# A change to a kernel

A Trainium2 kernel in raw Bass. Each change is traced through the code before it is run; then its result is given, and at the end why.

## The inputs

From the reference program:

~~~python
D_MODEL = 1024
BATCH = 1
SEQ = 512
DEPTH = 2
CHUNK = 64
N_MIXERS = 2
HEAD_SIZE = 64
N_HEADS = D_MODEL // HEAD_SIZE
D_FF = 4 * D_MODEL
CONV_WIDTH = 3
D_DECAY_LORA = 64
D_AAA_LORA = 64
D_MV_LORA = 32
D_GATE_LORA = 160
N_CONV_LAYERS = (DEPTH + 1) // 2
N_RWKV_LAYERS = DEPTH // 2
N_VRES = max(N_RWKV_LAYERS - 1, 0)
N_MOD = 6
NORM_EPS = 1e-6
GN_EPS = 64e-5
DEPTH_2 = 1
N_MEM = 256
RET_HEADS = 4
RET_DV = D_MODEL // 2 // RET_HEADS
RET_DK = RET_DV // 2
RET_QK_W = RET_HEADS * RET_DK
RET_V_W = RET_HEADS * RET_DV
DIFF_HEADS = 4
DIFF_DH = D_MODEL // 2 // DIFF_HEADS // 2
DIFF_DV = 2 * DIFF_DH
DIFF_QK_W = DIFF_HEADS * 2 * DIFF_DH
DIFF_V_W = DIFF_HEADS * DIFF_DV
MIX_W = RET_V_W + DIFF_V_W
IN_COLS = 2 * RET_QK_W + 2 * RET_V_W + 2 * DIFF_QK_W + DIFF_V_W
XATTN_HEADS = 4
XATTN_DH = D_MODEL // XATTN_HEADS
D_FF_2 = ((8 * D_MODEL // 3 + 127) // 128) * 128
RET_CHUNK = 128
Q_BLOCK = 128
ROPE_BASE = 10000.0
EPS = 1e-6
_drawn_inputs = setup_inputs
def setup_inputs(seed=0):
    out = dict(first_inputs(seed))
    for name, value in second_inputs(seed + 1).items():
        if name != "x":
            out[name + "_2"] = value
    return out
def setup_inputs(seed=0):
    import zlib
    import numpy as np
    out = dict(_drawn_inputs(seed))
    spreads = {}
    factors = {'rw_w1': 8.0,
     'rw_w2': 8.0,
     'rw_a0': 6.881,
     'rw_a1': 6.792,
     'rw_a2': 6.791,
     'rw_k_k': 2.892,
     'rw_ln_w': 6.559,
     'rw_ln_b': 8.0,
     'ffn1_norm_2': 6.202,
     'mix_norm_2': 3.218,
     'ret_out_norm_2': 8.0,
     'diff_lq1_2': 4.721,
     'diff_lk1_2': 8.0,
     'diff_out_norm_2': 25.355,
     'xattn_norm_2': 8.0,
     'mem_norm_2': 8.0,
     'ffn2_norm_2': 21.338,
     'final_norm_2': 8.016}
    for name, (base, spread) in spreads.items():
        noise = np.random.default_rng([zlib.crc32(name.encode()), seed]).standard_normal(out[name].shape)
        drawn = base * np.exp(spread * noise) if base else spread * noise
        out[name] = __import__('jax').numpy.asarray(drawn.astype(out[name].dtype))
    for name, factor in factors.items():
        out[name] = (out[name] * factor).astype(out[name].dtype)
    return out
~~~

## The kernel

This version passes the check below. Parts that the changes do not touch are left out, as marked.

~~~python
from contextlib import ExitStack
import math
from concourse import mybir
F32 = mybir.dt.float32
F32R = mybir.dt.float32r
U32 = mybir.dt.uint32
ALU = mybir.AluOpType
ACT = mybir.ActivationFunctionType
AX = mybir.AxisListType.X
MUL, ADD, SUB, MAXO = ALU.mult, ALU.add, ALU.subtract, ALU.max
VECS = ["g00", "g01", "g10", "g11", "final_g", "cw0", "cw1", "cw2",
        "mu0", "mu1", "mu2", "mu3", "mu4", "mu5", "w0", "a0", "k_k", "k_a", "r_k", "ln_w", "ln_b",
# ... lines 13 to 30 left out
DEPTH_K = {n: kc for n, _, _, kc in PROJ}
# ... lines 32 to 34 left out
    for name, kind, nb, kc in PROJ:
# ... lines 36 to 40 left out
WANT = pieces()
FIRST = {}
# ... lines 43 to 46 left out
HALT = FIRST["gw2"]
# ... lines 48 to 54 left out
        _, kind, a, k0, n = WANT[u]
# ... lines 56 to 71 left out
    def up(self, sem, *events, by=1):
        self.count[sem] += by
        for e in events:
            self.value[e] = (self.sems[sem], self.count[sem])
        return self.sems[sem], by
    def at(self, *event):
        return self.value[event] if self.counted else (None, 0)
# ... lines 79 to 82 left out
    def wait_ge(self, sem, value):
        if self.eng is not None and self.passed.get(sem.name, 0) < value:
            self.passed[sem.name] = value
            self.eng.wait_ge(sem, value)
class Counted:
    def then_inc(self, sem, by):
        return self
# ... lines 90 to 94 left out
class Banks:
    def __init__(self):
        self.place = {}
        self.again()
    def again(self):
        self.turn = 0
        self.before = {}
        self.held = set()
    def take(self, key, hold=False):
        while self.turn in self.held:
            self.turn = (self.turn + 1) % 8
        b = self.turn
        self.turn = (b + 1) % 8
        if hold:
            self.held.add(b)
        earlier, self.before[b], self.place[key] = self.before.get(b), key, b
        return b, earlier
    def take_two(self, key, hold=False):
# ... lines 113 to 115 left out
        self.turn = (b + 2) % 8
        earlier = [self.before[i] for i in (b, b + 1) if i in self.before]
        self.before[b] = self.before[b + 1] = key
        self.place[key] = b
# ... lines 120 to 122 left out
    def release(self, key, n=1):
        for i in range(n):
            self.held.discard(self.place[key] + i)
# ... lines 126 to 135 left out
def key_order():
    at = [[] for _ in range(25)]
# ... lines 138 to 147 left out
    for hf, i in enumerate([10, 14]):
# ... lines 149 to 151 left out
        for f in range(4):
            at[i + 2 + f].append(("spread", 4 * hf + f))
            at[i + 3 + f].append(("unit", 4 * hf + f))
# ... lines 155 to 195 stand in the diff
SCAN = scan_order()
ITEMS = [(h, q) for h in range(4) for q in range(4)]
# ... lines 198 to 207 left out
    at = [[] for _ in range(30)]
# ... lines 209 to 236 left out
    at[18] = [("out", 0), ("out", 1)] + at[18] + [("out", 2)] + [("spread", "diff", hh) for hh in range(3)]
# ... lines 238 to 248 left out
ATTENTION = attention_order()
XSCORE = [2, 2, 3, 3, 4, 4, 5, 5, 6, 6, 7, 7, 8, 8, 9, 9]
def memory_order():
    at = [[] for _ in range(20)]
# ... lines 253 to 263 left out
MEMORY = memory_order()
RESIDUAL = {"cw_out": ("x0", "c", "m0"), "mw2_0a": ("c", "c2", None), "mw2_0b": ("c2", "r", "r"),
# ... lines 266 to 271 left out
def build(nc, D, out):
    ctx = ExitStack()
    with ctx:
        def sb(name, shape, dt=F32):
# ... lines 276 to 282 left out
        S = Signals({n: ctx.enter_context(nc.semaphore("s_" + n)) for n in names})
        B = Banks()
        ps = ctx.enter_context(nc.psum_tensor("ps", [128, 8, 512], F32))
# ... lines 286 to 289 left out
        bones = sb("bones", [128, 128])
        cen = sb("cen", [128, 128])
        ones = sb("ones", [128, 128])
        negm = sb("negm", [128, 128])
        msk = sb("msk", [128, 480])
# ... lines 295 to 308 left out
        RG = SQ + 8192
        WK = RG + 40960
        def at_(name, off, shape, dt=F32):
            return nc.alloc_sbuf_tensor_at(name, shape, dt, offset=off)
        sqa = at_("sqa", SQ, [128, 4, 512])
        sqt = [sqa[:, 0], sqa[:, 1]]
# ... lines 315 to 331 left out
        LR = at_("LR", WK + 16416, [128, 2, 8, 512])
        VY = at_("VY", WK + 49184, [128, 2, 8, 512])
        KVA = at_("KVA", WK + 81952, [128, 3, 8, 512])
# ... lines 335 to 338 left out
        nb_ = at_("nb", RG, [128, 9728])
# ... lines 340 to 355 left out
        L, R = LR[:, 0], LR[:, 1]
        K, V, A = KVA[:, 0], KVA[:, 1], KVA[:, 2]
# ... lines 358 to 365 left out
        pr = [tmp_[:, i] for i in range(4)] + [T2[:, 0], T2[:, 1], GH[:, 0], GH[:, 1]]
        cmask = T2[:, 0]
# ... lines 368 to 377 stand in the diff
        Tb = [XF[:, 1024 * i:1024 * i + 1024] for i in range(3)]
# ... lines 379 to 388 stand in the diff
        gsq = sqa[:, 0:2].rearrange("p a (f t) -> p (a f) t", t=128)
        pair = lambda c: YT[:, :, 128 * c:128 * c + 128]
        c64 = lambda x: x.rearrange("p (c t) -> p c t", t=64)
        by64 = lambda x: x.rearrange("p (n t) -> p n t", t=64)
        jf = lambda x: x.rearrange("p (j f t) -> p j f t", j=2, f=4)
        fj = lambda x: x.rearrange("p (f j t) -> p j f t", j=2, f=4)
        half = lambda u: slice(64 * u, 64 * u + 64)
        P = lambda k: Pq[:, k]
# ... lines 397 to 415 left out
        def gate(name, m):
# ... lines 417 to 420 left out
        def taken(*key):
            return ps[:, B.place[key]]
        def taken_two(*key):
            return ps[:, B.place[key]:B.place[key] + 2]
        def odd(x, n):
            return x.rearrange("p (n two b) -> p n two b", two=2, b=n)[:, :, 1]
        def pe_program(pe, on):
            def bank(*key, hold=False):
                b, earlier = B.take(key, hold)
                if earlier is not None:
                    on.wait_ge(*S.at("free", *earlier))
                return ps[:, b]
            def bank_two(*key, hold=False):
                b, earlier = B.take_two(key, hold)
                for x in earlier:
                    on.wait_ge(*S.at("free", *x))
                return ps[:, b:b + 2]
# ... lines 438 to 444 left out
            def spread(tag, col=0):
# ... lines 446 to 451 left out
            def norm(tag):
# ... lines 453 to 478 left out
            def turn(o, x, events, sem, cols=4):
                for j in range(cols):
                    t = pe.transpose(o[:, 128 * j:128 * j + 128], x(j), ident[:, :])
                t.then_inc(*S.up(sem, *events))
# ... lines 483 to 540 left out
            def ready(c, f):
                on.wait_ge(*S.at("l", f))
# ... lines 543 to 551 stand in the diff
                if part in ("pa", "pk"):
                    o, x = bank_two(part, c, hf), A if part == "pa" else K
                    for i, f in enumerate(fs):
                        ready(c, f)
                        for u in range(2):
                            for p in range(2):
                                t = pe.matmul(o[half(u), p, 128 * i:128 * i + 128], x[half(p), f, tokens(u)], LR[half(p), :, f, tokens(u)],
# ... lines 559 to 571 stand in the diff
                    for i, f in enumerate(fs):
                        on.wait_ge(*S.at("VT", f))
                        for p in range(2):
                            for u in range(2):
                                n = 256 * p + 64 * i
                                t = pe.matmul(o[u][half(u), n:n + 64], Mak[half(u), n:n + 64], VT[half(u), c, 128 * f + 64 * p:128 * f + 64 * p + 64],
                                              start=True, stop=True)
                    t.then_inc(*S.up("mm_scan", ("full", "w", c, hf, 0), ("full", "w", c, hf, 1)))
                    turned(c, hf, -1)
# ... lines 581 to 608 stand in the diff
                on.wait_ge(*S.at("T", c, hf, lv))
                turn(o, lambda i: T[:, 128 * i:128 * i + 128], [("full", "tt", c, hf, lv)], "mm_scan")
            def through(c, u, part):
                cc = 2 * c + u
# ... lines 613 to 623 stand in the diff
                    for f in range(8):
                        for p in range(2):
# ... lines 626 to 631 stand in the diff
                        for hf in range(2):
                            on.wait_ge(*S.at("w", c, hf, u))
                            on.wait_ge(*S.at("T", c, hf, 4))
                        if cc:
                            on.wait_ge(*S.at("wk", cc, p))
                        for f in range(8):
                            n = 128 * f + 64 * p
# ... lines 639 to 674 stand in the diff
                    on.wait_ge(*S.at("gsq", c))
                    for f in range(8):
                        t = pe.matmul(o[:, 2 * f:2 * f + 2], gsq[:, f], bones[:, 0:128:64], start=True, stop=True)
                    t.then_inc(*S.up("mm_scan", ("full", "gsum", c)))
                if part == "spread":
                    o = taken_two("gn", c) if c == 3 else bank_two("gn", c)
                    on.wait_ge(*S.at("grec", c))
                    for f in range(8):
                        for p in range(2):
                            n = 16 * c + 2 * f + p
                            t = pe.matmul(o[half(p), f // 4, 128 * (f % 4):128 * (f % 4) + 128], ur[:, n:n + 1].to_broadcast([128, 64]),
                                          ident[:, :], start=True, stop=True)
                    t.then_inc(*S.up("mm_scan", ("full", "gn", c)))
                    if c == 3:
# ... lines 689 to 695 stand in the diff
                    on.wait_ge(*S.at("lo", u + k))
                    on.wait_ge(*S.at("ghlo", k))
                    s, w = SLOT[u + k], slice(128 * m, 128 * m + 128)
# ... lines 699 to 702 left out
            for x in SCAN:
                if x[0] == "norm":
# ... lines 705 to 725 stand in the diff
                    through(*x[1:])
            for m in range(8):
                B.release(("gw2", m))
# ... lines 729 to 849 left out
            def attend_in(first):
                def mid(i, place, places):
                    if i >= first and i - first + (18 if first == 0 else 0) < len(ATTENTION):
                        row = ATTENTION[i - first + (18 if first == 0 else 0)]
# ... lines 854 to 892 left out
            def recall_in(first):
                def mid(i, place, places):
                    row = MEMORY[first + i]
# ... lines 896 to 904 left out
        def act_program(act, on):
            weights = [0]
            warmed = [0]
            def ahead(u, limit):
                while weights[0] < min(u + AHEAD + 1, limit):
                    v = weights[0]
                    weights[0] += 1
                    if v in WHOLE:
                        continue
                    n = 128 * WANT[v][4]
                    on.wait_ge(*S.at("raw", v))
# ... lines 916 to 922 stand in the diff
                        on.wait_ge(*S.at("full", "ys", 7))
                    act.activation(WHs[:, SLOT[v], 0:n], raw_[:, v % NRAW, 0:n], ACT.Copy).then_inc(*S.up("w_hi", ("hi", v)))
# ... lines 925 to 940 left out
            def root(tag):
# ... lines 942 to 945 left out
            def spread(tag, o=rstd):
                on.wait_ge(*S.at("full", "rb", tag))
                act.activation(o, taken("rb", tag), ACT.Copy).then_inc(*S.up("a_norm", ("rstd", tag), ("free", "rb", tag)))
            def norm(tag):
# ... lines 950 to 962 left out
            def residual(name):
                def evac(m):
                    _, to, tag = RESIDUAL[name]
# ... lines 966 to 1123 left out
            def moved(dst, src, *key, event):
                on.wait_ge(*S.at("full", *key))
                act.activation(dst, src, ACT.Copy).then_inc(*S.up("a_scan", event, ("free", *key)))
            def group(c, hf, part):
                g = 2 * c + hf
                if part == "w":
# ... lines 1130 to 1152 stand in the diff
                                       ACT.Copy).then_inc(*S.up("a_scan", ("ys", cc), ("free", "ys", cc, p)))
            def group_norm(c, part):
                if part == "squares":
                    if c:
                        on.wait_ge(*S.at("full", "gsum", c - 1))
                    else:
                        on.wait_ge(*S.at("full", "bonus", 7))
# ... lines 1160 to 1165 left out
            for x in SCAN:
                if x[0] == "norm":
                    group_norm(*x[1:])
                if x == ("gate_in",):
                    on.wait_ge(*S.at("Y", 2, 1))
# ... lines 1171 to 1192 stand in the diff
            mlp(1)
# ... lines 1194 to 1368 left out
        def dve_program(dve, on):
            weights = [0]
            ada_next = [16]
            def ahead(u, limit):
                while weights[0] < min(u + AHEAD + 1, limit):
                    v = weights[0]
                    weights[0] += 1
                    if v in POOLED or v in WHOLE:
                        continue
                    s, n = SLOT[v], 128 * WANT[v][4]
                    on.wait_ge(*S.at("hi", v))
                    dve.tensor_tensor(WLs[:, s, 0:n], raw_[:, v % NRAW, 0:n], WHs[:, s, 0:n].bitcast(F32),
                                      SUB).then_inc(*S.up("w_lo", ("lo", v)))
# ... lines 1382 to 1628 left out
                            dve.tensor_scalar(u, taken("sums", f)[:, 0:32], 1e-24, None, MAXO).then_inc(*S.up("v_mix", ("mx", f), ("free", "sums", f)))
# ... lines 1630 to 1639 left out
            def receptance(m):
                on.wait_ge(*S.at("full", "wr", m))
                on.wait_ge(*S.at("e", m))
                dve.tensor_tensor(R[:, m], taken("wr", m), X[:, m], MUL).then_inc(*S.up("v_mix", ("R", m), ("free", "wr", m)))
            dense("wk", None, keys)
            dense("wr", receptance, lambda i: keys(i + 12))
            on.wait_ge(*S.at("fc", 7))
# ... lines 1647 to 1653 stand in the diff
                    near, far = o[:, :, :, 0], o[:, :, :, 1]
                    if part == "pa":
                        on.wait_ge(*S.at("R", 7))
                        dve.tensor_tensor(fj(T), near, m1, MUL).then_inc(*S.up("v_scan", ("T0", c, hf)))
                        dve.tensor_tensor(jf(units(Mbrb[c % 3], hf)), far, mR, MUL).then_inc(*S.up("v_scan", ("br", c, hf), ("free", "pa", c, hf)))
# ... lines 1659 to 1684 stand in the diff
                if part == "ls" and cc:
                    for hf in range(2):
                        on.wait_ge(*S.at("w", c, hf, u))
                    for p in range(2):
                        on.wait_ge(*S.at("full", "ls", cc, p))
                        dst = Wk[half(u), 512 * p:512 * p + 512]
                        dve.tensor_tensor(dst, dst, taken("ls", cc, p)[half(u)], ADD).then_inc(*S.up("v_scan", ("wk", cc, p), ("free", "ls", cc, p)))
                if part == "u":
                    on.wait_ge(*S.at("full", "u", cc, 1))
                    dve.tensor_copy(U[half(u), 512:1024], taken("u", cc, 1)[half(u)]).then_inc(*S.up("v_scan", ("U", cc, 1), ("free", "u", cc, 1)))
# ... lines 1695 to 1699 left out
                        dve.tensor_tensor(yv, yv, by64(taken("yu", cc)), ADD).then_inc(*S.up("v_scan", ("Y", c, u), ("free", "yu", cc)))
                    else:
                        dve.tensor_copy(yv, by64(taken("yu", cc))).then_inc(*S.up("v_scan", ("Y", c, u), ("free", "yu", cc)))
# ... lines 1703 to 1707 left out
                        dve.tensor_tensor(ST, ST, taken("state", cc), ADD).then_inc(*S.up("v_scan", ("S0", cc), ("free", "state", cc)))
                        on.wait_ge(*S.at("S0", cc))
                        dve.tensor_tensor(by64(ST), by64(ST), fb, MUL).then_inc(*S.up("v_scan", ("S", cc)))
                    else:
                        dve.tensor_tensor(by64(ST), by64(taken("state", cc)), fb, MUL).then_inc(*S.up("v_scan", ("S", cc), ("free", "state", cc)))
            def group_norm(c, part):
# ... lines 1714 to 1717 left out
                if part == "apply":
# ... lines 1719 to 1724 left out
                    dve.tensor_tensor(x, x, w, MUL).then_inc(*S.up("v_scan", ("gw", c)))
                    on.wait_ge(*S.at("gw", c))
                    on.wait_ge(*S.at("V3", 7))
                    dve.tensor_tensor(x, x, V[:, :, 128 * c:128 * c + 128], ADD).then_inc(*S.up("v_scan", ("o", c)))
            for x in SCAN:
                if x[0] == "norm":
                    group_norm(*x[1:])
                if x == ("gate_in",):
# ... lines 1733 to 1750 stand in the diff
                if x[0] == "group":
# ... lines 1752 to 1759 stand in the diff
                if m % 2 == 0:
# ... lines 1761 to 1775 left out
                    dve.tensor_tensor(rb, rb, taken("norm", "fg2")[:, 0:4], MUL).then_inc(*S.up("v_norm", ("ms2",), ("free", "norm", "fg2")))
# ... lines 1777 to 2090 left out
def kernel(**inp):
# ... lines 2092 to 2096 left out
    def blocks(w, m=128):
        K, N = w.shape
# ... lines 2099 to 2118 left out
    def kpieces(w, per=8):
        K, N = w.shape
        return w.reshape(K // 128, 128, N // (128 * per), 128 * per).transpose(2, 0, 1, 3)
    def woven(*ws):
        K = ws[0].shape[0]
# ... lines 2124 to 2199 left out
~~~

## The check

Each version is built for the chip and then run in the instruction-level simulator with its race detector on. The run must end, and the outputs must be finite and agree with the reference within bounds. A version can fail by a data race, a semaphore race, a deadlock, NaN or inf, wrong values, a read of memory that it has not written, or a refusal by the build. The simulator fills memory that was never written with NaN and refuses most reads of bytes that still belong to an earlier tile.

## Change 1, to the kernel above

~~~diff
--- before.py
+++ after.py
@@ -155,41 +155,32 @@
     return at
 KEYS = key_order()
 def scan_order():
-    part = {}
+    rounds = [[] for _ in range(9 * 3 + 18 + 6)]
     for c in range(4):
-        for hf in range(2):
-            levels = [x + str(lv) for lv in range(5) for x in "pqt"][:-1]
-            part["group", c, hf] = [("group", c, hf, x) for x in ["pa", "px", "pk", "w"] + levels]
+        end = 9 * c + 18
         for u in range(2):
-            n = (["at", "kt"] if u == 0 else []) + ["ls", "u", "y"] + (["state"] if c + u < 4 else [])
-            part["through", c, u] = [("through", c, u, x) for x in n]
-    part["turn"] = [("turn", 0), ("turn", 4)]
-    part["bonus"] = [("bonus", f, s) for f in range(8) for s in range(2)]
-    for c in range(3):
-        part["norm", c] = [("norm", c, x) for x in ("squares", "sums", "root", "spread", "apply")]
-    part["gate_in"] = [("gate_in",)]
-    groups = [("group", c, hf) for c in range(4) for hf in range(2)]
-    throughs = [("through", c, u) for c in range(4) for u in range(2)][:-1]
-    at, ended, live, out = dict.fromkeys(part, 0), set(), ["turn", "bonus"], []
-    while live or groups:
-        while groups and sum(x[0] == "group" for x in live) < 3:
-            live.append(groups.pop(0))
-        t = throughs[0] if throughs else None
-        if t and not any(x[0] == "through" for x in live) and ("group", t[1], 0) in ended and ("group", t[1], 1) in ended:
-            live.append(throughs.pop(0))
-        for x in list(live):
-            out.append(part[x][at[x]])
-            at[x] += 1
-            if at[x] == len(part[x]):
-                live.remove(x)
-                ended.add(x)
-                if x[0] == "through" and x[2] == 1:
-                    live.append(("norm", x[1]))
-                if x == ("norm", 2):
-                    live.append("gate_in")
-        if not live and not groups and throughs:
-            live.append(throughs.pop(0))
-    out += [("through", 3, 1, "ls"), ("gate_weights",), ("through", 3, 1, "u"), ("gate", 0), ("through", 3, 1, "y"), ("gate", 1)]
+            for i, x in enumerate(["ls", "u", "state", "y"]):
+                if not (c == 3 and u) and (c + u < 4 or x != "state"):
+                    rounds[end + 4 * u + i].append(("through", c, u, x))
+    for c in range(4):
+        for i, x in enumerate(["pa", "px", "pk", "w"] + [x + str(lv) for lv in range(5) for x in "pqt"][:-1]):
+            rounds[9 * c + i] += [("group", c, 0, x), ("group", c, 1, x)]
+        for i, x in enumerate(["at", "kt"]):
+            rounds[9 * c + (4 if c else 10) + i].append(("turned", c, x))
+    for f in range(8):
+        rounds[f // 3].append(("turn", f))
+        rounds[f].append(("bonus", f, 0))
+        rounds[f + 1].append(("bonus", f, 1))
+        rounds[f + 2].append(("bonus", f, 2))
+    for c in range(2):
+        for i, x in enumerate(["squares", "sums", "root", "spread", "apply"]):
+            rounds[9 * c + 26 + i].append(("norm", c, x))
+    rounds[44].append(("gate_in",))
+    rounds[46] += [("norm", 2, "squares"), ("gate_weights", 0)]
+    rounds[48] += [("norm", 2, "sums"), ("norm", 2, "root")]
+    out = [x for row in rounds for x in row]
+    out += [("through", 3, 1, "ls"), ("gate_weights", 1), ("through", 3, 1, "u"), ("norm", 2, "spread"), ("gate", 0),
+            ("through", 3, 1, "y"), ("norm", 2, "apply"), ("gate", 1)]
     for i, x in enumerate(("squares", "sums", "root", "spread", "apply")):
         out += [("norm", 3, x), ("gate", 2 + i)]
     return out + [("gate", 7)]
@@ -368,10 +359,10 @@
         VT = VY[:, 0].rearrange("p a t -> p (a t)").rearrange("p (c n) -> p c n", c=4)
         YT = VY[:, 1]
         nb = lambda i, n=512: nb_[:, 512 * i:512 * i + n]
-        XTb, TTb, Pb = [nb(i) for i in range(3)], [nb(3 + i) for i in range(3)], [nb_[:, 3072 + 256 * i:3328 + 256 * i] for i in range(3)]
-        Makb = [nb(8 + i) for i in range(3)]
+        XTb, Pb = [nb(2 * i, 1024) for i in range(2)], [nb(8 + i) for i in range(2)]
+        Makb = TTb = [nb(4 + i) for i in range(4)]
         ST = nb(18)
-        Wkb = [nb(12 + 2 * i, 1024) for i in range(3)]
+        Wkb = [nb(12, 1024), nb(10, 1024), nb(14, 1024)]
         U = sqa[:, 2:4].rearrange("p a t -> p (a t)")
         XF = X[:, :, :].rearrange("p f t -> p (f t)")
         T2F = T2[:, :, :].rearrange("p a t -> p (a t)")
@@ -379,10 +370,11 @@
         Mbrb = [HP[:, 1024 * i:1024 * i + 1024] for i in range(3)]
         Mkrb = [XF[:, 3072:4096], HP[:, 3072:4096], T2F]
         bc = lambda m, n: m.rearrange("p (o t) -> p o t", o=1).to_broadcast([128, n, m.shape[1]])
-        over = lambda m: m.rearrange("p (o q t) -> p o q t", o=1, q=1).to_broadcast([128, 2, 4, m.shape[1]])
-        mA, mR, mT, m1 = [over(msk[:, 64 * i:64 * i + 64]) for i in range(4)]
+        over = lambda m, n: m.rearrange("p (o q t) -> p o q t", o=1, q=1).to_broadcast([128, 2, n, m.shape[1]])
+        mA, mR, m1 = [over(msk[:, 64 * i:64 * i + 64], 4) for i in (0, 1, 3)]
+        mT = over(msk[:, 128:192], 8)
         id2 = bc(msk[:, 256:320], 8)
-        mP = lambda lv: over(msk[:, 320 + 32 * lv:352 + 32 * lv])
+        mP = lambda lv: over(msk[:, 320 + 32 * lv:352 + 32 * lv], 8)
         q4 = lambda x: x.rearrange("p (j t) -> p j t", j=4)
         q2 = lambda x: x.rearrange("p (j t) -> p j t", j=2)
         units = lambda x, hf: x[:, 512 * hf:512 * hf + 512]
@@ -543,9 +535,11 @@
                 on.wait_ge(*S.at("a2", f))
                 on.wait_ge(*S.at("K2", f))
                 on.wait_ge(*S.at("R", f))
+            def pair_bank(part, c, hf, lv=0):
+                return taken_two(part, c, lv) if hf else bank_two(part, c, lv)
             def group(c, hf, part):
                 g = 2 * c + hf
-                XT, TT, Pm, Mak = XTb[g % 3], TTb[g % 3], Pb[g % 3], Makb[g % 3]
+                XT, TT, Pm, Mak = XTb[c % 2], TTb[g % 4], Pb[c % 2], Makb[g % 4]
                 T = units(Tb[c % 3], hf)
                 fs = [4 * hf + i for i in range(4)]
                 tokens = lambda u: slice(128 * c + 64 * u, 128 * c + 64 * u + 64)
@@ -559,13 +553,15 @@
                                               start=True, stop=True)
                     t.then_inc(*S.up("mm_scan", ("full", part, c, hf)))
                 elif part == "px":
-                    o = bank_two("px", c, hf)
+                    o = pair_bank("px", c, hf)
                     for i, f in enumerate(fs):
                         for u in range(2):
                             for p in range(2):
-                                t = pe.matmul(o[half(u), p, 64 * i:64 * i + 64], L[half(p), f, tokens(u)], A[half(p), f, tokens(u)],
+                                n = 256 * hf + 64 * i
+                                t = pe.matmul(o[half(u), p, n:n + 64], L[half(p), f, tokens(u)], A[half(p), f, tokens(u)],
                                               start=True, stop=True)
-                    t.then_inc(*S.up("mm_scan", ("full", "px", c, hf)))
+                    if hf:
+                        t.then_inc(*S.up("mm_scan", ("full", "px", c)))
                 elif part == "w":
                     o = [bank("w", c, hf, 0), bank("w", c, hf, 1)]
                     on.wait_ge(*S.at("Mak", c, hf))
@@ -581,28 +577,37 @@
                 else:
                     lv = int(part[1:])
                     if part[0] == "p":
-                        o = bank_two("p", c, hf, lv)
-                        on.wait_ge(*S.at("XT", c, hf))
+                        o = pair_bank("p", c, hf, lv)
+                        on.wait_ge(*S.at("XT", c))
                         on.wait_ge(*S.at("T", c, hf, lv - 1))
                         for i in range(4):
                             for p in range(2):
                                 for u in range(2):
-                                    n, m = 256 * p + 64 * i, 128 * i + 64 * p
-                                    t = pe.matmul(o[half(p), u, 32 * i:32 * i + 32], XT[half(u), n:n + 64], odd(T[half(u), m:m + 64], 2 << lv),
+                                    n, m = 512 * p + 256 * hf + 64 * i, 128 * i + 64 * p
+                                    at = 128 * hf + 32 * i
+                                    t = pe.matmul(o[half(p), u, at:at + 32], XT[half(u), n:n + 64], odd(T[half(u), m:m + 64], 2 << lv),
                                                   start=True, stop=True)
-                        t.then_inc(*S.up("mm_scan", ("full", "p", c, hf, lv)))
+                        if hf:
+                            t.then_inc(*S.up("mm_scan", ("full", "p", c, lv)))
                     if part[0] == "q":
-                        o = bank_two("q", c, hf, lv)
+                        o = pair_bank("q", c, hf, lv)
                         on.wait_ge(*S.at("TT", c, hf, lv - 1))
-                        on.wait_ge(*S.at("P", c, hf, lv))
+                        on.wait_ge(*S.at("P", c, lv))
                         for i in range(4):
                             for u in range(2):
                                 for p in range(2):
-                                    t = pe.matmul(o[half(u), p, 32 * i:32 * i + 32], TT[half(p), 128 * i + 64 * u:128 * i + 64 * u + 64],
-                                                  Pm[half(p), 128 * u + 32 * i:128 * u + 32 * i + 32], start=True, stop=True)
-                        t.then_inc(*S.up("mm_scan", ("full", "q", c, hf, lv)))
+                                    at = 128 * hf + 32 * i
+                                    t = pe.matmul(o[half(u), p, at:at + 32], TT[half(p), 128 * i + 64 * u:128 * i + 64 * u + 64],
+                                                  Pm[half(p), 256 * u + at:256 * u + at + 32], start=True, stop=True)
+                        if hf:
+                            t.then_inc(*S.up("mm_scan", ("full", "q", c, lv)))
                     if part[0] == "t":
                         turned(c, hf, lv)
+            def tokens_first(c, part):
+                x = A if part == "at" else K
+                for hf in range(2):
+                    o = bank(part, c, hf)
+                    turn(o, lambda j: x[:, 4 * hf + j, 128 * c:128 * c + 128], [("full", part, c, hf)], "mm_scan")
             def turned(c, hf, lv):
                 T = units(Tb[c % 3], hf)
                 o = bank("tt", c, hf, lv)
@@ -613,11 +618,6 @@
                 cs = slice(128 * c + 64 * u, 128 * c + 64 * u + 64)
                 T, Mbr, Mkr, Wk = Tb[c % 3], Mbrb[c % 3], Mkrb[c % 3], Wkb[c % 3]
                 place = lambda f, p: 512 * (f // 4) + 256 * p + 64 * (f % 4)
-                if part in ("at", "kt"):
-                    x = A if part == "at" else K
-                    for hf in range(2):
-                        o = bank(part, c, hf)
-                        turn(o, lambda j: x[:, 4 * hf + j, 128 * c:128 * c + 128], [("full", part, c, hf)], "mm_scan")
                 if part == "ls" and cc:
                     o = [bank("ls", cc, 0), bank("ls", cc, 1)]
                     on.wait_ge(*S.at("S", cc - 1))
@@ -626,6 +626,12 @@
                             t = pe.matmul(o[p][half(u), 64 * f:64 * f + 64], L[half(p), f, cs], ST[half(p), 64 * f:64 * f + 64],
                                           start=True, stop=True)
                     t.then_inc(*S.up("mm_scan", ("full", "ls", cc, 0), ("full", "ls", cc, 1)))
+                    o = [bank("ys", cc, 0), bank("ys", cc, 1)]
+                    for f in range(8):
+                        for p in range(2):
+                            t = pe.matmul(o[p][half(p), 64 * f:64 * f + 64], ST[half(p), 64 * f:64 * f + 64], R[half(p), f, cs],
+                                          start=True, stop=True)
+                    t.then_inc(*S.up("mm_scan", ("full", "ys", cc)))
                 if part == "u":
                     for p in range(2):
                         o = bank("u", cc, p)
@@ -639,36 +645,42 @@
                             t = pe.matmul(o[half(u), 64 * f:64 * f + 64], T[half(u), n:n + 64],
                                           Wk[half(u), 512 * p + 64 * f:512 * p + 64 * f + 64], start=True, stop=True)
                         t.then_inc(*S.up("mm_scan", ("full", "u", cc, p)))
-                if part == "y":
-                    if cc:
-                        o = [bank("ys", cc, 0), bank("ys", cc, 1)]
+                    if cc < 7:
+                        o = bank("state", cc, hold=True)
+                        for hf in range(2):
+                            on.wait_ge(*S.at("turned", "at", c, hf))
+                            on.wait_ge(*S.at("turned", "kt", c, hf))
                         for f in range(8):
                             for p in range(2):
-                                t = pe.matmul(o[p][half(p), 64 * f:64 * f + 64], ST[half(p), 64 * f:64 * f + 64], R[half(p), f, cs],
-                                              start=True, stop=True)
-                        t.then_inc(*S.up("mm_scan", ("full", "ys", cc)))
-                    o = bank("yu", cc)
+                                n, v = slice(128 * c + 64 * p, 128 * c + 64 * p + 64), 128 * f + 64 * p
+                                pe.matmul(o[half(p), 64 * f:64 * f + 64], K[half(u), f, n], VT[half(u), c, v:v + 64], start=f == 0, stop=False)
+                    o = bank("yu", cc, hold=True)
+                    for f in range(8):
+                        for p in range(2):
+                            n, v = place(f, p), 128 * f + 64 * p
+                            pe.matmul(o[half(p), 64 * f:64 * f + 64], VT[half(u), c, v:v + 64], Mkr[half(u), n:n + 64], start=f == 0, stop=False)
+                if part == "state":
+                    o = taken("state", cc)
                     for p in range(2):
                         on.wait_ge(*S.at("U", cc, p))
                     for f in range(8):
                         for p in range(2):
-                            n, v = place(f, p), 128 * f + 64 * p
-                            pe.matmul(o[half(p), 64 * f:64 * f + 64], VT[half(u), c, v:v + 64], Mkr[half(u), n:n + 64], start=True, stop=False)
-                            t = pe.matmul(o[half(p), 64 * f:64 * f + 64], U[half(u), 512 * p + 64 * f:512 * p + 64 * f + 64], Mbr[half(u), n:n + 64],
-                                          start=False, stop=True)
-                    t.then_inc(*S.up("mm_scan", ("full", "yu", cc)))
-                if part == "state":
-                    o = bank("state", cc)
-                    for hf in range(2):
-                        on.wait_ge(*S.at("turned", "at", c, hf))
-                        on.wait_ge(*S.at("turned", "kt", c, hf))
+                            n = slice(128 * c + 64 * p, 128 * c + 64 * p + 64)
+                            t = pe.matmul(o[half(p), 64 * f:64 * f + 64], A[half(u), f, n], U[half(u), 512 * p + 64 * f:512 * p + 64 * f + 64],
+                                          start=False, stop=f == 7)
+                    t.then_inc(*S.up("mm_scan", ("full", "state", cc)))
+                    B.release(("state", cc))
+                if part == "y":
+                    o = taken("yu", cc)
+                    for p in range(2):
+                        on.wait_ge(*S.at("U", cc, p))
                     for f in range(8):
                         for p in range(2):
-                            n, v = slice(128 * c + 64 * p, 128 * c + 64 * p + 64), 128 * f + 64 * p
-                            pe.matmul(o[half(p), 64 * f:64 * f + 64], A[half(u), f, n], U[half(u), 512 * p + 64 * f:512 * p + 64 * f + 64],
-                                      start=True, stop=False)
-                            t = pe.matmul(o[half(p), 64 * f:64 * f + 64], K[half(u), f, n], VT[half(u), c, v:v + 64], start=False, stop=True)
-                    t.then_inc(*S.up("mm_scan", ("full", "state", cc)))
+                            n = place(f, p)
+                            t = pe.matmul(o[half(p), 64 * f:64 * f + 64], U[half(u), 512 * p + 64 * f:512 * p + 64 * f + 64], Mbr[half(u), n:n + 64],
+                                          start=False, stop=f == 7)
+                    t.then_inc(*S.up("mm_scan", ("full", "yu", cc)))
+                    B.release(("yu", cc))
             def group_norm(c, part):
                 if part == "sums":
                     o = bank("gsum", c)
@@ -689,7 +701,7 @@
                         B.release(("gn", c), 2)
             def gate_out(m):
                 u = FIRST["gw2"]
-                if m == 0:
+                if m == 1:
                     bank_two("gn", 3, hold=True)
                 o = bank("gw2", m, hold=True)
                 for k in range(2):
@@ -705,21 +717,20 @@
                     group_norm(*x[1:])
                 if x[0] == "gate":
                     gate_out(x[1])
+                if x[0] == "turned":
+                    tokens_first(*x[1:])
                 if x[0] == "turn":
-                    for f in range(x[1], x[1] + 4):
-                        o = bank("vt", f)
-                        on.wait_ge(*S.at("V", f))
-                        for j in range(4):
-                            t = pe.matmul(o[:, 128 * j:128 * j + 128], V[:, f, 128 * j:128 * j + 128], cen[:, :], start=True, stop=True)
-                        t.then_inc(*S.up("mm_scan", ("full", "vt", f)))
-                if x[0] == "bonus":
                     f = x[1]
-                    if x[2] == 0:
-                        on.wait_ge(*S.at("bn", f))
-                        o = bank("bonus", f, hold=True)
-                        pe.matmul(o, bones[:, :], sqt[f % 2], start=True, stop=True).then_inc(*S.up("mm_scan", ("full", "bonus", f)))
-                    else:
-                        B.release(("bonus", f))
+                    o = bank("vt", f)
+                    on.wait_ge(*S.at("V", f))
+                    for j in range(4):
+                        t = pe.matmul(o[:, 128 * j:128 * j + 128], V[:, f, 128 * j:128 * j + 128], cen[:, :], start=True, stop=True)
+                    t.then_inc(*S.up("mm_scan", ("full", "vt", f)))
+                if x[0] == "bonus" and x[2] == 1:
+                    f = x[1]
+                    on.wait_ge(*S.at("bn", f))
+                    o = bank("bonus", f)
+                    pe.matmul(o, bones[:, :], sqt[f % 2], start=True, stop=True).then_inc(*S.up("mm_scan", ("full", "bonus", f)))
                 if x[0] == "group":
                     group(*x[1:])
                 if x[0] == "through":
@@ -916,7 +927,8 @@
                     if v in EARLIER:
                         on.wait_ge(*S.at("used", EARLIER[v]))
                     if v == HALT:
-                        on.wait_ge(*S.at("full", "w", 3, 1, 1))
+                        for hf in range(2):
+                            on.wait_ge(*S.at("T", 3, hf, 4))
                         on.wait_ge(*S.at("full", "u", 5, 1))
                     if v == HALT + 2:
                         on.wait_ge(*S.at("full", "u", 7, 1))
@@ -1130,23 +1142,23 @@
                     for u in range(2):
                         dst = Wkb[c % 3][half(u)].rearrange("p (q n) -> p q n", q=2)[:, :, 256 * hf:256 * hf + 256]
                         moved(dst, q2(taken("w", c, hf, u)[half(u)]), "w", c, hf, u, event=("w", c, hf, u))
-                    moved(TTb[g % 3], taken("tt", c, hf, -1), "tt", c, hf, -1, event=("TT", c, hf, -1))
+                    moved(TTb[g % 4], taken("tt", c, hf, -1), "tt", c, hf, -1, event=("TT", c, hf, -1))
                 elif part[0] == "t":
                     lv = int(part[1:])
-                    moved(TTb[g % 3], taken("tt", c, hf, lv), "tt", c, hf, lv, event=("TT", c, hf, lv))
+                    moved(TTb[g % 4], taken("tt", c, hf, lv), "tt", c, hf, lv, event=("TT", c, hf, lv))
+            def tokens_first(c, part):
+                x = A if part == "at" else K
+                on.wait_ge(*S.at("bn", 7))
+                for hf in range(2):
+                    moved(x[:, 4 * hf:4 * hf + 4, 128 * c:128 * c + 128], q4(taken(part, c, hf)), part, c, hf,
+                          event=("turned", part, c, hf))
             def through(c, u, part):
                 cc = 2 * c + u
-                if part in ("at", "kt"):
-                    x = A if part == "at" else K
-                    on.wait_ge(*S.at("V2", 7))
-                    for hf in range(2):
-                        moved(x[:, 4 * hf:4 * hf + 4, 128 * c:128 * c + 128], q4(taken(part, c, hf)), part, c, hf,
-                              event=("turned", part, c, hf))
                 if part == "u":
                     if cc == 0:
                         on.wait_ge(*S.at("fce"))
                     moved(U[half(u), 0:512], taken("u", cc, 0)[half(u)], "u", cc, 0, event=("U", cc, 0))
-                if part == "y" and cc:
+                if part == "ls" and cc:
                     on.wait_ge(*S.at("full", "ys", cc))
                     for p in range(2):
                         act.activation(YT[half(p), :, 64 * cc:64 * cc + 64], by64(taken("ys", cc, p)[half(p)]),
@@ -1171,22 +1183,25 @@
                     for j in range(2):
                         on.wait_ge(*S.at("gk", j))
                         act.activation(GHs[:, 0, j], GH[:, j], ACT.Copy).then_inc(*S.up("a_scan", ("ghhi", j)))
-                if x == ("gate_weights",):
-                    ahead(HALT - 1, len(WANT))
-                if x[0] == "bonus" and x[2] == 1:
+                if x[0] == "gate_weights":
+                    ahead(HALT - 2 + x[1], len(WANT))
+                if x[0] == "turned":
+                    tokens_first(*x[1:])
+                if x[0] == "bonus" and x[2] == 2:
                     f = x[1]
                     on.wait_ge(*S.at("V2", f))
                     act.activation(V[:, f], V[:, f], ACT.Identity, bias=vc("ln_b", f)).then_inc(*S.up("a_scan", ("V3", f)))
                 if x[0] == "turn":
-                    for f in range(x[1], x[1] + 4):
-                        moved(VT[:, :, 128 * f:128 * f + 128], taken("vt", f).rearrange("p (c n) -> p c n", c=4), "vt", f,
-                              event=("VT", f))
+                    f = x[1]
+                    moved(VT[:, :, 128 * f:128 * f + 128], taken("vt", f).rearrange("p (c n) -> p c n", c=4), "vt", f, event=("VT", f))
                 if x[0] == "group":
                     group(*x[1:])
                 if x[0] == "through":
                     through(*x[1:])
-            ahead(FIRST["w_o"], len(WANT))
+            ahead(FIRST["w_o"] - 2, len(WANT))
             for m in range(8):
+                if m in (2, 4):
+                    ahead(FIRST["w_o"] - 2 + m // 2, len(WANT))
                 on.wait_ge(*S.at("og", m))
                 act.activation(MX[0][0][:, m], YT[:, m], ACT.Copy).then_inc(*S.up("a_in", ("oghi", m)))
             dense("w_o", residual("w_o"))
@@ -1647,7 +1662,7 @@
             dve.tensor_tensor(fct[:, :, 0:7], fct[:, :, 0:7], lmid[:, :, 1:8], ADD).then_inc(*S.up("v_mix", ("fct",)))
             def group(c, hf, part):
                 g = 2 * c + hf
-                T, Pm = units(Tb[c % 3], hf), Pb[g % 3]
+                T, Pm, XT = units(Tb[c % 3], hf), Pb[c % 2], XTb[c % 2]
                 if part in ("pa", "pk"):
                     on.wait_ge(*S.at("full", part, c, hf))
                     o = taken_two(part, c, hf).rearrange("p q (f r t) -> p q f r t", r=2, t=64)
@@ -1659,26 +1674,28 @@
                         on.wait_ge(*S.at("T0", c, hf))
                         dve.tensor_tensor(by64(T), by64(T), id2, ADD).then_inc(*S.up("v_scan", ("T", c, hf, -1)))
                     else:
-                        dve.tensor_tensor(jf(Makb[g % 3]), near, mA, MUL).then_inc(*S.up("v_scan", ("Mak", c, hf)))
+                        dve.tensor_tensor(jf(Makb[g % 4]), near, mA, MUL).then_inc(*S.up("v_scan", ("Mak", c, hf)))
                         dve.tensor_tensor(jf(units(Mkrb[c % 3], hf)), far, mR, MUL).then_inc(*S.up("v_scan", ("Mkr", c, hf), ("free", "pk", c, hf)))
-                if part == "px":
-                    on.wait_ge(*S.at("full", "px", c, hf))
-                    o = taken_two("px", c, hf)[:, :, 0:256].rearrange("p q (f t) -> p q f t", t=64)
-                    dve.tensor_tensor(jf(XTb[g % 3]), o, mT, MUL).then_inc(*S.up("v_scan", ("XT", c, hf), ("free", "px", c, hf)))
-                if part[0] == "p" and part[1:].isdigit():
+                if part == "px" and hf:
+                    on.wait_ge(*S.at("full", "px", c))
+                    o = taken_two("px", c, 0).rearrange("p q (f t) -> p q f t", t=64)
+                    dve.tensor_tensor(XT.rearrange("p (q f t) -> p q f t", q=2, t=64), o, mT, MUL).then_inc(
+                        *S.up("v_scan", ("XT", c), ("free", "px", c, 0)))
+                if part[0] == "p" and part[1:].isdigit() and hf:
                     lv = int(part[1:])
-                    on.wait_ge(*S.at("full", "p", c, hf, lv))
-                    o = taken_two("p", c, hf, lv)[:, :, 0:128].rearrange("p u (f t) -> p u f t", t=32)
-                    dve.tensor_tensor(Pm.rearrange("p (u f t) -> p u f t", u=2, f=4), o, mP(lv),
-                                      MUL).then_inc(*S.up("v_scan", ("P", c, hf, lv), ("free", "p", c, hf, lv)))
-                if part[0] == "q":
+                    on.wait_ge(*S.at("full", "p", c, lv))
+                    o = taken_two("p", c, lv)[:, :, 0:256].rearrange("p u (f t) -> p u f t", t=32)
+                    dve.tensor_tensor(Pm.rearrange("p (u f t) -> p u f t", u=2, t=32), o, mP(lv),
+                                      MUL).then_inc(*S.up("v_scan", ("P", c, lv), ("free", "p", c, lv)))
+                if part[0] == "q" and hf:
                     lv = int(part[1:])
                     n = 2 << lv
-                    x = T.rearrange("p (f j m two b) -> p j f m two b", f=4, j=2, two=2, b=n)[:, :, :, :, 1]
-                    on.wait_ge(*S.at("full", "q", c, hf, lv))
-                    o = taken_two("q", c, hf, lv)[:, :, 0:128].rearrange("p j (f m b) -> p j f m b", f=4, b=n)
-                    dve.tensor_tensor(x[:, 0], x[:, 0], o[:, 0], ADD).then_inc(*S.up("v_scan", ("half", c, hf, lv)))
-                    dve.tensor_tensor(x[:, 1], x[:, 1], o[:, 1], ADD).then_inc(*S.up("v_scan", ("T", c, hf, lv), ("free", "q", c, hf, lv)))
+                    x = Tb[c % 3].rearrange("p (f j m two b) -> p j f m two b", f=8, j=2, two=2, b=n)[:, :, :, :, 1]
+                    on.wait_ge(*S.at("full", "q", c, lv))
+                    o = taken_two("q", c, lv)[:, :, 0:256].rearrange("p j (f m b) -> p j f m b", f=8, b=n)
+                    dve.tensor_tensor(x[:, 0], x[:, 0], o[:, 0], ADD).then_inc(*S.up("v_scan", ("half", c, lv)))
+                    dve.tensor_tensor(x[:, 1], x[:, 1], o[:, 1], ADD).then_inc(
+                        *S.up("v_scan", ("T", c, 0, lv), ("T", c, 1, lv), ("free", "q", c, lv)))
             def through(c, u, part):
                 cc = 2 * c + u
                 Wk = Wkb[c % 3]
@@ -1733,18 +1750,18 @@
                     for j in range(2):
                         on.wait_ge(*S.at("ghhi", j))
                         dve.tensor_tensor(GHs[:, 1, j], GH[:, j], GHs[:, 0, j].bitcast(F32), SUB).then_inc(*S.up("v_scan", ("ghlo", j)))
-                if x == ("gate_weights",):
-                    ahead(HALT - 1, len(WANT))
+                if x[0] == "gate_weights":
+                    ahead(HALT - 2 + x[1], len(WANT))
                 if x[0] == "bonus":
                     f = x[1]
                     if x[2] == 0:
                         on.wait_ge(*S.at("R", f))
                         on.wait_ge(*S.at("K2", f))
                         if f >= 2:
-                            on.wait_ge(*S.at("V2", f - 2))
+                            on.wait_ge(*S.at("full", "bonus", f - 2))
                         dve.scalar_tensor_tensor(out=sqt[f % 2], in0=R[:, f], scalar=vc("r_k", f), in1=K[:, f], op0=MUL,
                                                  op1=MUL).then_inc(*S.up("v_scan", ("bn", f)))
-                    else:
+                    if x[2] == 2:
                         on.wait_ge(*S.at("full", "bonus", f))
                         on.wait_ge(*S.at("full", "vt", f))
                         dve.tensor_tensor(V[:, f], V[:, f], taken("bonus", f), MUL).then_inc(*S.up("v_scan", ("V2", f), ("free", "bonus", f)))
@@ -1752,8 +1769,10 @@
                     group(*x[1:])
                 if x[0] == "through":
                     through(*x[1:])
-            ahead(FIRST["w_o"], len(WANT))
+            ahead(FIRST["w_o"] - 2, len(WANT))
             for m in range(8):
+                if m in (2, 4):
+                    ahead(FIRST["w_o"] - 2 + m // 2, len(WANT))
                 on.wait_ge(*S.at("full", "gw2", m))
                 on.wait_ge(*S.at("o", 3))
                 dve.tensor_tensor(YT[:, m], YT[:, m], taken("gw2", m), MUL).then_inc(*S.up("v_evac", ("og", m), ("free", "gw2", m)))
~~~

### Trace

1. Hunks in order.
   - `scan_order`: an explicit table of 51 rounds. `px`/`p`/`q` of both halves are adjacent; `turned` becomes its own item; bonus has three steps; norm 2 and `gate_weights` are split.
   - Buffers: `XTb` nb 0-3, `Makb = TTb` nb 4-7, `Pb` nb 8-9, `Wkb` nb 12, 10, 14; masks widened to 8.
   - PE group: `px`, `p`, `q` share one bank pair per chunk.
   - PE through: `ys` moves into `ls`. `state` and `yu` open in `u`, are held, and close in `state` and `y`.
   - PE gate, turn, bonus: `gn` 3 is taken at gate 1; the bonus bank is no longer held.
   - ACT: the HALT waits, TT modulo 4, `turned` waiting on `bn` 7, `ys` evacuated at `ls`, split weight loads.
   - DVE: merged evacuations, weaker `sqt` wait, split weight loads.

2. Table. Chunk c runs `pa` at round 9c, `px` 9c+1, `pk` 9c+2, `w` 9c+3, `p0` 9c+4, through `p4` 9c+16 and `q4` 9c+17. Its through starts at 9c+18: u=0 takes +0..+3, u=1 +4..+7. The largest index is the gate round 48, inside 51. `c + u < 4` drops `state` only for (3,1), which agrees with `if cc < 7`. (3,1) is appended in the tail as ls, u, y.

3. Buffer extents. nb is 9728 wide. XT occupies 0-2047, Mak/TT 2048-4095, P 4096-5119, Wk 6144-7167, 5120-6143 and 7168-8191, ST 9216-9727. These are disjoint and inside. Does TT overwrite a live Mak? ACT writes TT after `("full","tt",c,hf,-1)`, which PE raises after the `w` matmuls. The Trainium skill's TensorE page has matmuls complete in program order, so Mak has been read. The next Mak on that slot (chunk c+2) waits for `full pk` at round 9c+20, past `q4` at 9c+17. XT returns at 9c+19 after `p4` at 9c+16, and P at 9c+22 after 9c+17. All are ordered through PE's counter.

4. Tb, Mbr, Mkr and Wk modulo 3: chunk 3 writes Tb[0] and Mbr[0] at round 27, Mkr[0] at 29, Wk[0] at 30. Chunk 0's last uses are `u` at 23 and `y` at 25. Ordered.

5. Index arithmetic. `px` writes column 256·hf+64i of bank p. DVE views the pair as (q,f=8,t=64) and writes XT at 512q+64f; PE reads 512p+256hf+64i, equal at p=1, hf=1, i=3: 960. `p` writes 128hf+32i in bank u; P lies at 256u+32f; `q` reads 256u+at. `q` evacuates Tb with f=8, where f·128 equals 512hf+128i. At lv=4, n=32 and m=1, so the split still holds. Keys: `pair_bank` uses ("px",c,0), ("p",c,lv), ("q",c,lv), and the DVE frees carry those names. Both `T` events c,0 and c,1 rise on the second add, after `half` on the same counter, so later waits cover both adds.

6. Can hf=0's `q` wait on something produced only after it? `P c lv` comes from DVE at `p`, hf=1, waiting for `full p`, which PE raises at `p`, hf=1, one round before. Closed. Row tiles: `px` sends row half p to bank p, `p` row half u to bank u, `q` row half p to bank p, so no bank mixes row tiles.

7. Held accumulation. `state`: K·VT with `start=f == 0` for p=0 and p=1, then A·U with start=False. By the skill's PSUM page, first_mm clears the whole bank over the written quadrants. p=0 covers quadrants 0-1 and p=1 quadrants 2-3, each before any other column of its half. f=1..7 then find clear bits and overwrite, and the second pass finds set bits and adds. `yu` has the same shape in its own bank. No other start enters, because both banks are held. For cc=7 only `yu` is opened.

8. ST. `ls` cc and `ys` cc both read ST in item `ls`; DVE rewrites ST only after `full state`, later on PE. K and A in `state`: `u` waits for all four `turned` events, and A is read later still. U waits remain in `state` and `y`.

9. `turned`. ACT overwrites A and K after the transposes, so after `pa`, `px`, `pk` of that chunk on PE. DVE also reads K for the bonus; `bn` 7 covers every such read. Chunk 0 runs it at 10-11, after `bn` 7 at round 7.

10. Bonus. `sqt[f % 2]` is rewritten after `full bonus f-2`, the only reader. V2 still waits for `full vt f`. Bank reuse: a bonus bank is freed one round late, at DVE's (f,2). In round 3 the `w` items take w,w,tt,w,w,tt, and the last of these can land on bonus 1's bank. DVE has no work in `w`, so it reaches (1,2) without needing PE. In rounds 4-9 each bonus bank comes round only after its release. No cycle.

11. Other late frees. `gn` 0 is taken at round 29 and freed at `apply` in round 30. Round 30 takes tt,tt,w,w,tt,w,w,tt, which can reach it, but DVE then owes only `y` cc=2, whose `full yu` precedes. Closed. `gsum` 0 is taken at round 27; round 28 takes u,u,state,yu, p2 (2) and px of chunk 3 (2) before `root`. Could px land on gsum's bank? With no skip, the eighth bank is that one. If DVE frees it, DVE would first sit at `px`; if ACT frees it, ACT has no `px` or `p` work and gets there. The freeing line, and `take_two`'s search, are left out, so no finding rests on this.

12. Weights. HALT now waits for `T 3 hf 4` (round 44) and `u 5 1` (round 41), both before `gate_weights 0` at 46. HALT+2 waits for `u 7 1` and `ys 7`. `ys 7` now rises in `ls`, and `u 7 1` rises inside the p loop and, of ACT's work, needs only what comes earlier. Slot addresses are left out; the live remainder at HALT is nb 12-13 and ST, as in the old layout.

13. Tail banks. Gate 0 holds one; gate 1 takes `gn` 3 (2) and one; by gate 4, seven are held. `spread` 3 releases two, and gates 5-7 fill eight, waiting for `apply` 3, which needs no gate. `gsum` 3 finds three free banks at five held. `gate_in` at 44 follows Y 2 1 at 43; the home of `GHs` is left out.

14. Forecast. No printed line leaves an access unordered or a value misplaced. The riskiest new access is the split accumulation in `state`/`yu`, closed by `hold=True` with `start=f == 0` per half. What remains is the bank rotation at round 28. A pass is expected.

Verdict before the run: it passes the check (chance of passing: 76 in 100).

### Result

The version passed the check. It also gave the right result on a Trainium2 chip.

## Why change 1 passed

A near version failed with a data race:

~~~text
PsumBankConflict: PSUM bank conflict (core 0): DVE READ(ps) and the earlier PE WRITE(ps) both use PSUM bank 0, partitions 0-31, and nothing orders them: the earlier instruction is PE instruction #3121 and engine DVE is only synchronized with PE instructions through #3108.
Prior Instruction I-3604 :  PE Matmult out=[dt.float32@ps_set+448:[[4096, 64], [1, 64]]] in=[dt.float32@KVA_72_set+11776:[[12288, 64], [1, 64]], dt.float32@LR_70_set+3584:[[8192, 64], [1, 64]]] start_tensor_calc=True stop_tensor_calc=True tile_size=(64, 64) tile_position=(0, 0) 
[cut]
~~~

From that version to this one (the hunks that bear on the fault; 8 others are left out):

~~~diff
--- before.py
+++ after.py
@@ -560,5 +561,6 @@
                                 t = pe.matmul(o[half(u), p, n:n + 64], L[half(p), f, tokens(u)], A[half(p), f, tokens(u)],
                                               start=True, stop=True)
-                    t.then_inc(*S.up("mm_scan", ("full", "px", c, hf)))
+                    if hf:
+                        t.then_inc(*S.up("mm_scan", ("full", "px", c)))
                 elif part == "w":
                     o = [bank("w", c, hf, 0), bank("w", c, hf, 1)]
@@ -577,18 +579,19 @@
                     if part[0] == "p":
                         o = pair_bank("p", c, hf, lv)
-                        on.wait_ge(*S.at("XT", c, hf))
+                        on.wait_ge(*S.at("XT", c))
                         on.wait_ge(*S.at("T", c, hf, lv - 1))
                         for i in range(4):
                             for p in range(2):
                                 for u in range(2):
-                                    n, m = 256 * p + 64 * i, 128 * i + 64 * p
+                                    n, m = 512 * p + 256 * hf + 64 * i, 128 * i + 64 * p
                                     at = 128 * hf + 32 * i
                                     t = pe.matmul(o[half(p), u, at:at + 32], XT[half(u), n:n + 64], odd(T[half(u), m:m + 64], 2 << lv),
                                                   start=True, stop=True)
-                        t.then_inc(*S.up("mm_scan", ("full", "p", c, hf, lv)))
+                        if hf:
+                            t.then_inc(*S.up("mm_scan", ("full", "p", c, lv)))
                     if part[0] == "q":
                         o = pair_bank("q", c, hf, lv)
                         on.wait_ge(*S.at("TT", c, hf, lv - 1))
-                        on.wait_ge(*S.at("P", c, hf, lv))
+                        on.wait_ge(*S.at("P", c, lv))
                         for i in range(4):
                             for u in range(2):
@@ -596,6 +599,7 @@
                                     at = 128 * hf + 32 * i
                                     t = pe.matmul(o[half(u), p, at:at + 32], TT[half(p), 128 * i + 64 * u:128 * i + 64 * u + 64],
-                                                  Pm[half(p), 128 * u + 32 * i:128 * u + 32 * i + 32], start=True, stop=True)
-                        t.then_inc(*S.up("mm_scan", ("full", "q", c, hf, lv)))
+                                                  Pm[half(p), 256 * u + at:256 * u + at + 32], start=True, stop=True)
+                        if hf:
+                            t.then_inc(*S.up("mm_scan", ("full", "q", c, lv)))
                     if part[0] == "t":
                         turned(c, hf, lv)
@@ -1655,9 +1661,7 @@
             on.wait_ge(*S.at("fc", 7))
             dve.tensor_tensor(fct[:, :, 0:7], fct[:, :, 0:7], lmid[:, :, 1:8], ADD).then_inc(*S.up("v_mix", ("fct",)))
-            def pair_free(part, c, hf, lv=0):
-                return [("free", part, c, lv)] if hf else []
             def group(c, hf, part):
                 g = 2 * c + hf
-                T, Pm = units(Tb[c % 3], hf), Pb[g % 4]
+                T, Pm, XT = units(Tb[c % 3], hf), Pb[c % 2], XTb[c % 2]
                 if part in ("pa", "pk"):
                     on.wait_ge(*S.at("full", part, c, hf))
@@ -1673,22 +1677,24 @@
                         dve.tensor_tensor(jf(Makb[g % 4]), near, mA, MUL).then_inc(*S.up("v_scan", ("Mak", c, hf)))
                         dve.tensor_tensor(jf(units(Mkrb[c % 3], hf)), far, mR, MUL).then_inc(*S.up("v_scan", ("Mkr", c, hf), ("free", "pk", c, hf)))
-                if part == "px":
-                    on.wait_ge(*S.at("full", "px", c, hf))
-                    o = taken_two("px", c, 0)[:, :, 256 * hf:256 * hf + 256].rearrange("p q (f t) -> p q f t", t=64)
-                    dve.tensor_tensor(jf(XTb[g % 4]), o, mT, MUL).then_inc(*S.up("v_scan", ("XT", c, hf), *pair_free("px", c, hf)))
-                if part[0] == "p" and part[1:].isdigit():
+                if part == "px" and hf:
+                    on.wait_ge(*S.at("full", "px", c))
+                    o = taken_two("px", c, 0).rearrange("p q (f t) -> p q f t", t=64)
+                    dve.tensor_tensor(XT.rearrange("p (q f t) -> p q f t", q=2, t=64), o, mT, MUL).then_inc(
+                        *S.up("v_scan", ("XT", c), ("free", "px", c, 0)))
+                if part[0] == "p" and part[1:].isdigit() and hf:
                     lv = int(part[1:])
-                    on.wait_ge(*S.at("full", "p", c, hf, lv))
-                    o = taken_two("p", c, lv)[:, :, 128 * hf:128 * hf + 128].rearrange("p u (f t) -> p u f t", t=32)
-                    dve.tensor_tensor(Pm.rearrange("p (u f t) -> p u f t", u=2, f=4), o, mP(lv),
-                                      MUL).then_inc(*S.up("v_scan", ("P", c, hf, lv), *pair_free("p", c, hf, lv)))
-                if part[0] == "q":
+                    on.wait_ge(*S.at("full", "p", c, lv))
+                    o = taken_two("p", c, lv)[:, :, 0:256].rearrange("p u (f t) -> p u f t", t=32)
+                    dve.tensor_tensor(Pm.rearrange("p (u f t) -> p u f t", u=2, t=32), o, mP(lv),
+                                      MUL).then_inc(*S.up("v_scan", ("P", c, lv), ("free", "p", c, lv)))
+                if part[0] == "q" and hf:
                     lv = int(part[1:])
                     n = 2 << lv
-                    x = T.rearrange("p (f j m two b) -> p j f m two b", f=4, j=2, two=2, b=n)[:, :, :, :, 1]
-                    on.wait_ge(*S.at("full", "q", c, hf, lv))
-                    o = taken_two("q", c, lv)[:, :, 128 * hf:128 * hf + 128].rearrange("p j (f m b) -> p j f m b", f=4, b=n)
-                    dve.tensor_tensor(x[:, 0], x[:, 0], o[:, 0], ADD).then_inc(*S.up("v_scan", ("half", c, hf, lv)))
-                    dve.tensor_tensor(x[:, 1], x[:, 1], o[:, 1], ADD).then_inc(*S.up("v_scan", ("T", c, hf, lv), *pair_free("q", c, hf, lv)))
+                    x = Tb[c % 3].rearrange("p (f j m two b) -> p j f m two b", f=8, j=2, two=2, b=n)[:, :, :, :, 1]
+                    on.wait_ge(*S.at("full", "q", c, lv))
+                    o = taken_two("q", c, lv)[:, :, 0:256].rearrange("p j (f m b) -> p j f m b", f=8, b=n)
+                    dve.tensor_tensor(x[:, 0], x[:, 0], o[:, 0], ADD).then_inc(*S.up("v_scan", ("half", c, lv)))
+                    dve.tensor_tensor(x[:, 1], x[:, 1], o[:, 1], ADD).then_inc(
+                        *S.up("v_scan", ("T", c, 0, lv), ("T", c, 1, lv), ("free", "q", c, lv)))
             def through(c, u, part):
                 cc = 2 * c + u
~~~

The easiest place to break is the bank pair that both halves of a chunk now share: `pair_bank` gives hf=1 the banks hf=0 took. In the near version PE raised `("full", "px", c, hf)` after each half, and DVE read `taken_two("px", c, 0)[:, :, 256 * hf:256 * hf + 256]` while PE went on writing the other columns.

The message fits. The write at ps+448 is 256 + 3·64, so hf=1, i=3. KVA+11776 is A with f=7, and LR+3584 is L with f=7, so chunk 0, u=0, p=0. In loop order that is the 13th of 16 matmuls of hf=1, and #3108 + 13 = #3121; #3108 is then the last matmul of hf=0. The DVE read is not printed; likely it is the hf=0 evacuation.

Disjoint columns do not help. The PSUM skill page forbids two engines in one bank and quadrant at once, and measured wrong data and error 1004.

This version signals only under `if hf:` with `("full", "px", c)`, and DVE evacuates the whole pair under `if part == "px" and hf`. PE's in-order completion makes that one signal cover both halves. `p` and `q` follow the same form. `pa` and `pk` keep a pair per half.

The trace in hindsight. The forecast was right. Step 6 came nearest: it notes that `full p` is raised at hf=1 and that the results come from DVE at hf=1. It used this only to exclude a deadlock, and never asked whether DVE could read a shared bank while PE filled its other half. That risk was closed only in passing, and step 14 named another access, the held accumulation, as the riskiest.

Step 2 is false in "the gate round 48": round 48 holds `("through", 3, 0, "y")` and norm 2's sums and root, no gate item. The index 48 and the bound 51 stand.

Step 11 left open `take_two`'s search and the line freeing `gsum`; steps 12 and 13 left open the slot addresses and the home of `GHs`. The pass settles these for the simulated run.

To carry over. When two groups come to share a PSUM bank, check that the reader's wait covers the last matmul of both groups, or that the second group's matmuls wait for the read, because disjoint columns of one bank and quadrant still collide.
